# A change to a kernel

A Trainium2 kernel in Tile. Each change is traced through the code before it is run; then its result is given, and at the end why.

## The inputs

From the reference program:

~~~python
D_MODEL = 1024
BATCH = 1
SEQ = 1024
DEPTH = 1
CHUNK = 64
N_META = 16
EPS = 1e-6
ATT_HEADS = 8
ATT_KV_HEADS = 2
ATT_HEAD_DIM = 64
WINDOW = 128
WINDOW_CHUNKS = WINDOW // CHUNK
GLA_HEADS = 4
GLA_DK = 64
GLA_DV = 128
GLA_GATE_RANK = 16
GLA_GATE_TEMP = 16.0
D_FF = 2816
ATT_Q = ATT_HEADS * ATT_HEAD_DIM
ATT_KV = ATT_KV_HEADS * ATT_HEAD_DIM
GLA_QK = GLA_HEADS * GLA_DK
GLA_V = GLA_HEADS * GLA_DV
SPLITS = (ATT_Q, ATT_KV, ATT_KV, GLA_QK, GLA_QK, GLA_V, GLA_V, GLA_GATE_RANK, D_MODEL, D_MODEL)
D_IN = ATT_Q + 2 * ATT_KV + 2 * GLA_QK + 2 * GLA_V + GLA_GATE_RANK + 2 * D_MODEL
kernel_name = "hybrid_swa_sink_alibi_gla_macaron_meta"
_drawn_inputs = setup_inputs
def setup_inputs(seed: int = 0) -> dict:
    key = jax.random.key(seed)
    ks = jax.random.split(key, 24)
    f32 = jnp.float32
    def nrm(k, shape, scale):
        return jax.random.normal(k, shape, f32) * scale
    def gain(k, shape):
        return 1.0 + 0.02 * jax.random.normal(k, shape, f32)
    return {
        "x": nrm(ks[0], (BATCH, SEQ, D_MODEL), 1.0),
        "meta_tokens": nrm(ks[1], (N_META, D_MODEL), 1.0),
        "ffn1_norm": gain(ks[2], (DEPTH, D_MODEL)),
        "ffn1_w_gate": nrm(ks[3], (DEPTH, D_MODEL, D_FF), D_MODEL ** -0.5),
        "ffn1_w_up": nrm(ks[4], (DEPTH, D_MODEL, D_FF), D_MODEL ** -0.5),
        "ffn1_w_down": nrm(ks[5], (DEPTH, D_FF, D_MODEL), D_FF ** -0.5),
        "mix_norm": gain(ks[6], (DEPTH, D_MODEL)),
        "w_in": nrm(ks[7], (DEPTH, D_MODEL, D_IN), D_MODEL ** -0.5),
        "gla_gate_w": nrm(ks[8], (DEPTH, GLA_GATE_RANK, GLA_QK), GLA_GATE_RANK ** -0.5),
        "gla_gate_b": nrm(ks[9], (DEPTH, GLA_QK), 0.1),
        "gla_out_norm": gain(ks[10], (DEPTH, GLA_DV)),
        "att_sinks": nrm(ks[11], (DEPTH, ATT_HEADS), 1.0),
        "w_branch_att": nrm(ks[12], (DEPTH, ATT_Q, D_MODEL), ATT_Q ** -0.5),
        "w_branch_gla": nrm(ks[13], (DEPTH, GLA_V, D_MODEL), GLA_V ** -0.5),
        "w_out": nrm(ks[14], (DEPTH, D_MODEL, D_MODEL), D_MODEL ** -0.5),
        "ffn2_norm": gain(ks[15], (DEPTH, D_MODEL)),
        "ffn2_w_gate": nrm(ks[16], (DEPTH, D_MODEL, D_FF), D_MODEL ** -0.5),
        "ffn2_w_up": nrm(ks[17], (DEPTH, D_MODEL, D_FF), D_MODEL ** -0.5),
        "ffn2_w_down": nrm(ks[18], (DEPTH, D_FF, D_MODEL), D_FF ** -0.5),
        "final_norm": gain(ks[19], (D_MODEL,)),
    }
def setup_inputs(seed=0):
    import zlib
    import numpy as np
    out = dict(_drawn_inputs(seed))
    spreads = {}
    factors = {'ffn1_norm': 5.711,
     'mix_norm': 4.098,
     'gla_gate_b': 3.993,
     'gla_out_norm': 8.0,
     'att_sinks': 64.0,
     'ffn2_norm': 20.742,
     'final_norm': 8.045}
    for name, (base, spread) in spreads.items():
        noise = np.random.default_rng([zlib.crc32(name.encode()), seed]).standard_normal(out[name].shape)
        drawn = base * np.exp(spread * noise) if base else spread * noise
        out[name] = __import__('jax').numpy.asarray(drawn.astype(out[name].dtype))
    for name, factor in factors.items():
        out[name] = (out[name] * factor).astype(out[name].dtype)
    return out
~~~

## The kernel

This version passes the check below. Parts that the changes do not touch are left out, as marked.

~~~python
from contextlib import ExitStack
import concourse.bass as bass
import concourse.tile as tile
from concourse import mybir
from concourse.masks import make_identity
from concourse._compat import with_exitstack
F32 = mybir.dt.float32
F32R = mybir.dt.float32r
BF16 = mybir.dt.bfloat16
U32 = mybir.dt.uint32
I32 = mybir.dt.int32
AF = mybir.ActivationFunctionType
ALU = mybir.AluOpType
PSUM = bass.MemoryType.PSUM
P = 128
D = 1024
KT = D // P
# ... lines 18 to 33 left out
):
# ... lines 35 to 44 left out
        return psp.tile([P, 512], F32, tag="ps", name=name)
# ... lines 46 to 71 left out
    def mm(ps, wh, wl, xh, xl, between=()):
        n = len(wh)
        for k in range(n):
            if k < len(between):
                between[k]()
            nc.tensor.matmul(ps, wh[k], xh[k], start=(k == 0), stop=False)
            nc.tensor.matmul(ps, wh[k], xl[k], start=False, stop=False)
            nc.tensor.matmul(ps, wl[k], xh[k], start=False, stop=(k == n - 1))
# ... lines 80 to 82 left out
    class Weights:
        def __init__(self, ws, rs):
            self.ws, self.rs, self.i, self.j = ws, rs, 0, 0
        def raw(self, views, eng=None):
            pool = self.rs[self.j % len(self.rs)]
            self.j += 1
            raw = pool.tile([P, 1024], F32, tag="raw", name="raw")
            for rows, dst, src in views:
                (eng or nc.sync).dma_start(out=dst(raw[rows, :]), in_=src)
            return raw
        def cut(self, raw, cols=1024, eng=None, pinned=False):
# ... lines 94 to 103 left out
    ALLROWS = slice(0, P)
    def cols_view(w, c0, m=P, k=KT):
# ... lines 106 to 109 left out
    def ktiles(hl, m=P, k=KT):
# ... lines 111 to 113 left out
    NAMES = [n for _, _, n in PRODUCTS]
    WHERE = ((0, 0), (0, 0), (0, 1), (4, 1), (4, 1), (0, 1), (4, 0))
    WB = 512
# ... lines 117 to 120 left out
        return r_main.tile([P, 1024], F32, tag="raw", name="raw")
# ... lines 122 to 129 left out
    class Seven:
# ... lines 131 to 157 left out
        def plain_raw(self, views, raw=None):
            raw = raw or raw_tile()
            for rows, dst, src in views:
                nc.sync.dma_start(out=dst(raw[rows, :]), in_=src)
            return raw
        def plain_cut(self, raw, eng=None, whole=True):
            hi, lo = self.ring_tile("whi"), self.ring_tile("wlo")
            def cut(at, n):
                nc.scalar.copy(hi[:, at:at + n], raw[:, at:at + n])
                (eng or nc.vector).tensor_sub(lo[:, at:at + n], raw[:, at:at + n], hi[:, at:at + n].bitcast(F32))
            if not whole:
                return (hi, lo), [lambda at=at: cut(at, WB) for at in (0, WB)]
            cut(0, 2 * WB)
            return hi, lo
        def plain_weights(self, views, raw=None):
            return self.plain_cut(self.plain_raw(views, raw))
# ... lines 174 to 186 left out
        def token_sums(self, ub, between):
# ... lines 188 to 192 left out
            def cut(n, k, src):
                self.tops[n][k] = self.halves(self.operand(False, "tt"), src[k])
            for n, bs in (("T2", b22), ("T1", b11)):
                for k in range(4):
                    cut(n, k, bs)
                    between(n, k)
            def fourth(ks):
                for k in ks:
                    nc.vector.tensor_sub(b21[k], b21[k], b22[k])
                    cut("T4", k, b21)
            self.pending += [lambda k=k: cut("T3", k, b12) for k in range(4)] + [lambda k=k: fourth((k, k + 1)) for k in (0, 2)]
# ... lines 204 to 228 left out
        def pump(self):
            free = not self.pending
            if self.pending:
                self.pending.pop(0)()
# ... lines 233 to 235 left out
        def gate_up(self, f):
            raws = []
            for w in (self.wg, self.wu):
                raws.append(raw_tile() if f % 2 else self.ext_tile())
                nc.sync.dma_start(out=raws[-1].rearrange("p (k m) -> p k m", k=KT),
# ... lines 241 to 278 left out
        def inner_sums(self, bs):
# ... lines 280 to 296 left out
            def cut(n):
# ... lines 298 to 301 left out
            self.pending += [lambda k=k: sums(k) for k in range(2)] + [lambda n=n: cut(n) for n in ("T2", "T1", "T3", "T4")]
# ... lines 303 to 325 left out
        def inner_product(self, i, w, ps, first):
            h = WB // 2
            for k, (xh, xl) in enumerate(self.inner[PRODUCTS[i][2]]):
                wh, wl = w[:, k * P:k * P + P], w[:, h + k * P:h + k * P + P]
                for at, (y, z) in enumerate(((wh, xh), (wh, xl), (wl, xh))):
                    nc.tensor.matmul(ps, y, z, start=(first and k == 0 and at == 0), stop=(at == 2 and k == 1), skip_group_check=True)
        def two_features(self, f):
# ... lines 333 to 351 left out
            cut = self.inner_weights(gs[0].a["A12"], a12)
            h0, h1 = slice(0, q), slice(q, 2 * q)
            def inner(i):
# ... lines 355 to 358 left out
                self.inner_product(i, cut(i), ps[k], first)
# ... lines 360 to 374 left out
            def between():
                pump()
                if steps:
                    steps.pop(0)()
# ... lines 379 to 425 left out
        def down(self, h_src):
            self.h = [[None] * 2 for _ in range(KT)]
            AHEAD, LATE = 2, 4
            self.ts, old, coming = {}, [(m, c) for m in range(KT) for c in range(2)], []
# ... lines 430 to 436 left out
            for step in range(2 * NG):
                half = step % 2
                last = step == 2 * NG - 1
                for i, (r, c) in enumerate(WHERE):
# ... lines 441 to 450 left out
                    w = made.pop(0)
# ... lines 452 to 464 left out
                    if step and i in (1, 4):
                        if step > 1:
                            m, c, x = coming.pop(0)
                            nc.vector.tensor_add(self.h[m][c], self.h[m][c], x)
                        if old and not last:
                            m, c = old.pop(0)
# ... lines 471 to 484 left out
    class Group:
# ... lines 486 to 497 left out
        def product(self, i, w, ts, cols, which, turn):
# ... lines 499 to 503 left out
            for k, (x, c) in enumerate(zip(ts[PRODUCTS[i][2]], cols)):
                wh, wl = w[:, c:c + P], w[:, WB + c:WB + c + P]
                xh, xl = x if isinstance(x, tuple) else (x[:, 0:n], x[:, n:])
                for at, (y, z) in enumerate(((wh, xh), (wh, xl), (wl, xh))):
# ... lines 508 to 533 left out
    extra = [ffn1.operand(False, "rawx", F32)[:, 0:1024] for _ in range(2)]
# ... lines 535 to 542 left out
    def warm(n):
        for _ in range(n):
# ... lines 545 to 551 left out
    head_raws = [raw_tile() for _ in range(2)]
# ... lines 553 to 567 left out
    x_dram = dram.tile([2, KT, P, N1], F32, name="x_dram")
    CH = ((0, 0, 256), (0, 256, 264), (1, 0, 256), (1, 256, 264))
    ub = [[None] * KT, [None] * KT]
    B = [[None] * KT, [None] * KT]
    def square_x(t, w=P, eng=None):
        sqx = tmp.tile([P, 2 * TW], BF16, tag="t", name="sqx")[0:w, 0:D]
        a, to = xt[t][0:w, :], xs[0:w, t:t + 1]
# ... lines 575 to 579 left out
    def turn_x(q, m):
        c, c0, n = CH[q]
        sl = slice(m * P, (m + 1) * P)
# ... lines 583 to 594 left out
    def first_put(q, m, ps):
        c, c0, n = CH[q]
        if c0 == 0:
            ub[0][m], B[0][m] = ffn1.block("ub"), ffn1.operand(True, "tb")
        g, cols = vec[:, G1 + m:G1 + m + 1], slice(c0, c0 + n)
        hi, lo = B[0][m][:, cols], B[0][m][:, N1 + c0:N1 + c0 + n]
        nc.scalar.activation(hi, ps, AF.Copy, scale=g)
        nc.vector.scalar_tensor_tensor(lo, ps, g, hi.bitcast(F32), op0=ALU.mult, op1=ALU.subtract)
# ... lines 603 to 611 left out
        c, c0, n = CH[q]
        if c0 == 0:
            ub[1][m], B[1][m] = ffn1.block("ub"), ffn1.operand(False, "tb")
        raw = s_pool.tile([P, WB], F32, tag="s", name="xr")[:, 0:n]
# ... lines 616 to 627 left out
        c, c0, n = CH[q]
# ... lines 629 to 637 left out
        c, c0, n = CH[q]
# ... lines 639 to 647 left out
    def head_products(q, ws, hooks, both=False):
        c, c0, n = CH[q]
        pss = [bank(x)[:, 0:n] for x in ("pg", "pu")]
        at = 0
        for i, k in [(i, k) for k in range(KT) for i in range(2)] if both else [(i, k) for i in range(2) for k in range(KT)]:
# ... lines 653 to 655 left out
            wh, wl = [w[:, k * P:(k + 1) * P] for w in ws[i]]
            xh, xl = B[c][k][:, c0:c0 + n], B[c][k][:, N1 + c0:N1 + c0 + n]
            nc.tensor.matmul(pss[i], wh, xh, start=(k == 0), stop=False)
            nc.tensor.matmul(pss[i], wh, xl, start=False, stop=False)
            nc.tensor.matmul(pss[i], wl, xh, start=False, stop=(k == KT - 1))
        return pss
    def empty(f, q, pss):
        c, c0, n = CH[q]
# ... lines 664 to 667 left out
        c, c0, n = CH[q]
# ... lines 669 to 688 left out
    def cut(f, i, eng=None):
        return lambda: heads[f].append(ffn1.plain_cut(head_raws[2 * f + i], eng))
    def later():
        while behind:
            behind.pop(0)()
# ... lines 694 to 705 left out
    def emptied(f, q):
        return lambda: empty(f, q, done.pop((f, q)))
    def out_of(f, q):
        def go():
            rest = head_out(f, q, done.pop((f, q), None))
# ... lines 711 to 713 left out
    turned = [turn_x(0, m) for m in range(KT)]
    keeps = []
    for m in range(KT):
        keeps.append(first_put(0, m, turned[m]))
# ... lines 718 to 720 left out
    hooks = {
        (0, 0): {6: [cut(1, 0)], 9: keeps, 12: [do(square_x, 1, eng=v), cut(1, 1)]},
# ... lines 723 to 727 left out
        (1, 1): {4: [do(spread, 1)], 5: [emptied(0, 1)], 7: [do(spread, 2), do(spread, 3)],
                 **{8 + m: [put(2, m)] for m in range(KT)}},
        (2, 0): {2: [emptied(1, 1)], 3: [out_of(0, 0)], **{4 + m: [put(3, m)] for m in range(KT)}, 13: [out_of(1, 0)]},
# ... lines 731 to 753 left out
    def between(n, k):
        if (n, k) in (("T2", 1), ("T2", 3), ("T1", 2), ("T1", 3)):
            ends.pop(0)()
# ... lines 757 to 766 left out
    wo_dram = {x: dram.tile([4, P, 1024], F32, name=f"wo{x}") for _, x, _ in MIXED}
    FIRST = [NF - LAST + f for f in range(LAST)] + [0]
    gu_dram = {f: {x: dram.tile([P, 1024], F32, name=f"gu{f}{x}") for _, x, _ in MIXED} for f in FIRST}
# ... lines 770 to 813 left out
    class Spare:
# ... lines 815 to 819 left out
        def turn(self, free):
            self.now += 1
            for x in self.lanes:
                if x.job is None and self.jobs and x.at <= self.now:
                    what, of = self.jobs.pop(0)
# ... lines 825 to 845 left out
    sqs = [ffn1.operand(True, "sqs", F32) for _ in range(3)]
# ... lines 847 to 849 left out
    u_hi = [atile(f"uh{m}", F32R, act) for m in range(KT)]
    u_lo = [atile(f"ul{m}", F32R, act) for m in range(KT)]
# ... lines 852 to 856 left out
    h_dram = dram.tile([KT, P, S], F32, name="h_dram")
# ... lines 858 to 882 left out
    def scaled(m, c):
        u = ub[m][c]
        nc.vector.scalar_tensor_tensor(u, u, vec[:, GM + m:GM + m + 1], accs[c], op0=ALU.mult, op1=ALU.mult)
        for to, at, n in ((c * 512, 0, 512), (S + 8 * c, 512, NM // 2)):
            hi, lo = u_hi[m][:, to:to + n], u_lo[m][:, to:to + n]
# ... lines 888 to 898 left out
    for c in range(2):
        if c:
            more_sqs = [ffn1.operand(True, "sq2", F32) for _ in range(2)]
            sq2 += [x[:, i * N1:(i + 1) * N1] for x in more_sqs for i in range(2)]
        for m in range(KT):
# ... lines 904 to 920 left out
            if c == 0:
                if m:
                    add_square(0, m)
                if m in (1, 3):
                    hw[m // 2] = ktiles(wt.cut(raws[m // 2], eng=nc.gpsimd))
# ... lines 926 to 939 left out
        return singles[(bank_turn[0] - 1) // 2 % 2].tile([P, 512], F32, tag="ps", name=name)
    CH_T = [(0, 512), (512, 256), (768, 272)]
# ... lines 942 to 949 left out
    def run_late():
        while late:
            late.pop(0)()
    def ev_keep(dst, scale=None):
        def evac(ps, c0, n):
# ... lines 955 to 957 left out
        return evac
    def ev_tok(i):
        def evac(ps, c0, n):
# ... lines 961 to 974 left out
        return evac
    plain_evac = [ev_keep(gk_dram[0]), ev_keep(gk_dram[1]), ev_keep(gq_dram[0], 0.125), ev_keep(gq_dram[1], 0.125),
                  ev_keep(gr_dram[0])]
    def together(pairs, hooks=()):
        pss = [(i, c0, n, bank("pj")) for i, (c0, n) in pairs]
        for k in range(KT):
            if k in hooks:
                hooks[k]()
            for i, c0, n, ps in pss:
                wh, wl = [w[k] for w in hw[i]]
                xh, xl = u_hi[k][:, c0:c0 + n], u_lo[k][:, c0:c0 + n]
                nc.tensor.matmul(ps[:, 0:n], wh, xh, start=(k == 0), stop=False)
                nc.tensor.matmul(ps[:, 0:n], wh, xl, start=False, stop=False)
                nc.tensor.matmul(ps[:, 0:n], wl, xh, start=False, stop=(k == KT - 1))
        for i, c0, n, ps in pss:
            plain_evac[i](ps, c0, n)
    GR = 2 * NM
    def low_weights():
        raw = wt.raw(cols_view(w_in, C_GL, NM))
        w2 = w_main.tile([P, 1024], F32R, tag="w", name="w2", align_bytes=128)[:, 0:KT * 2 * NM].rearrange("p (k m) -> p k m", k=KT)
        rv = raw[:, 0:KT * NM].rearrange("p (k m) -> p k m", k=KT)
# ... lines 996 to 998 left out
    def low_rank(w2):
        for c0, n in CH_T:
            ps = bank("pj")
            for k in range(KT):
                nc.tensor.matmul(ps[0:2 * NM, 0:n], w2[:, k, :], u_hi[k][:, c0:c0 + n], start=(k == 0), stop=False)
                nc.tensor.matmul(ps[0:2 * NM, 0:n], w2[:, k, :], u_lo[k][:, c0:c0 + n], start=False, stop=(k == KT - 1))
# ... lines 1005 to 1008 left out
    def second_scales():
        for m in range(1, KT):
            add_square(1, m)
        dgs[1] = scales_of_half(1, bank("tot"))
    together([(0, CH_T[0]), (1, CH_T[0])], {k: (lambda k=k: scaled(k, 0)) for k in range(3, KT)})
    hw[2] = ktiles(wt.cut(raws[2]))
    together([(2, CH_T[0])], {4: second_scales})
    hw[3] = ktiles(wt.cut(raws[3]))
    together([(3, CH_T[0])], {4: lambda: scales_to_rows(1, (bank("rep"), bank("rep")), dgs[1])})
    for m in range(KT):
        scaled(m, 1)
    together([(i, ch) for i in range(2) for ch in CH_T[1:]])
    hw[4] = ktiles(wt.cut(wt.raw(plain_views[4])))
# ... lines 1022 to 1034 left out
    for k in range(4):
        nc.sync.dma_start(out=b12_dram[k, 0], in_=u_hi[k][:, 512:S].bitcast(F32))
        nc.sync.dma_start(out=b12_dram[k, 1], in_=u_lo[k][:, 512:S].bitcast(F32))
# ... lines 1038 to 1047 left out
    def halves_of(m, c):
        return u_hi[m][:, c * 512:(c + 1) * 512], u_lo[m][:, c * 512:(c + 1) * 512]
# ... lines 1050 to 1058 left out
    def q_views(i):
        return [(ALLROWS, lambda r, g=g: r.rearrange("p (k g d) -> p k g d", k=KT, g=2)[:, :, g, :], wq[:, :, g, i, :]) for g in range(2)]
# ... lines 1061 to 1067 left out
    def gate_out(m, i, c, x):
# ... lines 1069 to 1071 left out
        if m < KT:
# ... lines 1073 to 1091 left out
        ps = bank("z")[:, 0:n]
        nc.tensor.matmul(ps, gw[:, p * P:(p + 1) * P], glow[0:3 * GR, c0:c0 + n], start=True, stop=True)
        nc.scalar.activation(e, ps, AF.Abs, bias=bg)
        nc.vector.tensor_scalar(b, ps, bg, 0.0, op0=ALU.add, op1=ALU.min)
        yield
        nc.scalar.activation(e, e, AF.Exp, scale=-1.0)
        yield
        nc.scalar.activation(e, e, AF.Ln, bias=1.0)
        yield
        w = min(n, P)
        for a in range(0, n, w):
            nc.vector.tensor_tensor_scan(b[:, a:a + w], b[:, a:a + w], e[:, a:a + w], 0.0, op0=ALU.add, op1=ALU.subtract)
        if n == NM:
            nc.vector.tensor_scalar(e, b, -1.0, b[:, n - 1:n], op0=ALU.mult, op1=ALU.add)
            yield
            nc.scalar.activation(e, e, AF.Exp, scale=1.0 / 16.0)
            yield
            nc.vector.tensor_mul(e, k, e)
            nc.sync.dma_start(out=km_dram[p], in_=e)
            return
        q, d, f = [g8.block(x) for x in ("q", "d", "f")]
        nc.sync.dma_start(out=q, in_=gq_dram[p, :, c0:c0 + n])
        by = lambda t: t.rearrange("p (a b) -> p a b", b=P)
        at = lambda i: by(b)[:, :, i:i + 1].to_broadcast([P, n // P, P])
        nc.vector.tensor_tensor(by(d), at(P - 1), by(b), op=ALU.subtract)
        nc.vector.tensor_tensor(by(f), by(b), at(63), op=ALU.subtract)
        yield
        def out(x, src):
            nc.sync.dma_start(out=scaled_dram[x][p, :, c0:c0 + n], in_=src)
        nc.scalar.activation(e, b, AF.Exp, scale=1.0 / 16.0)
        nc.scalar.activation(d, d, AF.Exp, scale=1.0 / 16.0)
        nc.vector.tensor_copy(dec[p][:, c0 // P:(c0 + n) // P, :], by(e)[:, :, P - 1:P])
        yield
        nc.vector.tensor_mul(e, q, e)
        out("qi", e)
        nc.vector.tensor_mul(d, k, d)
        out("kd", d)
        nc.scalar.activation(b, f, AF.Exp, scale=1.0 / 16.0)
        nc.scalar.activation(f, f, AF.Exp, scale=-1.0 / 16.0)
        yield
        nc.vector.tensor_mul(q, q, b)
        out("qm", q)
        nc.vector.tensor_mul(k, k, f)
        out("km", k)
    pieces = [[(p, *CH_FR[0])] if c == 0 else [(p, *CH_FR[1]), (p, S, NM)] for p in range(2) for c in range(2)]
    AHEAD, cols = 2, [k * P for k in range(4)]
    g8.ring = [w_main] * 6
    group, follow = gate_weights(-4), gate_weights(-2)
    made = [group.weights(i) for i in range(AHEAD)]
    group.sums(nc.vector)
    manual = tc.manual_schedule(engines={nc.scalar.engine, nc.vector.engine, nc.tensor.engine})
    manual.__enter__()
    def load_q(i, c, x):
        nc.sync.dma_start(out=x, in_=q_dram[i, :, c * 512:(c + 1) * 512])
        return x
    later_parts = Spare([6], [Lane(ttile)], 2, 2)
    first_w = []
    for m in range(-4, 16, 2):
        if m == 14:
            wt.ws = [w_main]
            first_raws = [wt.raw(cols_view(w_in, c)) for c in (C_AK, C_AV)]
        if m == 10:
            later_parts.rest()
            q_raws = [load_q(i, 0, ttile("qr")) for i in range(4)]
        others = [decay(*x) for x in pieces.pop(0)] if m >= KT else []
        xs = {}
        for i in range(7):
            j = i + AHEAD
            if j < 7:
                made.append(group.weights(j))
            elif follow:
                made.append(follow.weights(j - 7))
                if j == 8:
                    follow.sums(nc.vector)
            gate_evac(m, i, group.product(i, made.pop(0), g8.tops, cols, 0, m), xs)
            if m == 14 and i > 4:
                first_w.append(wt.cut(first_raws[i - 5]))
            if m < KT:
                later_parts.turn(True)
            for o in others:
                next(o, None)
        group, follow = follow, gate_weights(m + 4) if m + 4 < 16 else None
    manual.__exit__(None, None, None)
# ... lines 1175 to 1189 stand in the diff
    right = ExitStack()
    qp = right.enter_context(tc.tile_pool(name="qp", bufs=1, side="right", reuse_waits="tile"))
    mix, att = ExitStack(), ExitStack()
    g_pool = mix.enter_context(tc.tile_pool(name="gp", bufs=3))
    ap_ = att.enter_context(tc.tile_pool(name="att", bufs=1, reuse_waits="tile"))
    MB = 18
    KB = P + MB
    W = 3 * 64 + MB
    qs = [qp.tile([P, 16, 256], F32R, tag="qs", name=f"qs{g}", bufs=2, align_bytes=128) for g in range(2)]
    kh = [ap_.tile([P, 8 * KB], F32R, name=f"kh{g}") for g in range(2)]
    kl = ap_.tile([P, 8 * KB], F32R, name="kl")
    vcat = ap_.tile([P, 8 * KB], F32, name="vcat")
    vz = [ap_.tile([P, 3, 7 * 64], F32R, name=f"vz{i}") for i in range(3)]
    bias = ap_.tile([P, 8, W], F32, name="bias")
    def blocks(t):
        return t.rearrange("p (a b) -> p a b", b=KB)
    zero = sml.tile([P, 64], F32, tag="zero", name="zero", bufs=1)
    nc.gpsimd.memset(zero, 0.0)
    for t in (kh[0], kh[1], kl, vcat):
        nc.gpsimd.tensor_copy(blocks(t)[:, :, NM:MB], zero[:, 0:8 * (MB - NM)].rearrange("p (a b) -> p a b", b=MB - NM))
    for t in vz:
        nc.gpsimd.tensor_copy(t[:, :, 320:384], zero.unsqueeze(1).to_broadcast([P, 3, 64]))
    def build_bias():
        sink = sml.tile([P, 8], F32, tag="sink", name="sink", bufs=1)
        nc.gpsimd.dma_start(out=sink, in_=att_sinks.rearrange("o h -> (o h)").partition_broadcast(P))
        for par in range(2):
            ndi = ap_.tile([P, 512], I32, tag="pt", name="ndi", bufs=6)[:, 0:W]
            nd = ap_.tile([P, 512], F32, tag="pt", name="nd", bufs=6)[:, 0:W]
            nb = P if par == 0 else 64
            nc.gpsimd.memset(ndi[:, nb:nb + MB], 0)
            nc.gpsimd.iota(ndi[:, 0:nb], pattern=[[-1, nb]], base=P, channel_multiplier=1)
            nc.gpsimd.iota(ndi[:, nb + MB:W], pattern=[[-1, W - MB - nb]], base=P - nb, channel_multiplier=1)
            nc.gpsimd.tensor_copy(nd, ndi)
            for c0, n in ((0, nb), (nb + MB, W - MB - nb)):
                nc.gpsimd.tensor_scalar(nd[64:P, c0:c0 + n], nd[64:P, c0:c0 + n], -64.0, None, op0=ALU.add)
            pos = ap_.tile([P, 512], F32, tag="pt", name="pos", bufs=6)[:, 0:W]
            nc.gpsimd.tensor_scalar(pos, nd, 0.0, 2.0, op0=ALU.max, op1=ALU.mult)
            nc.gpsimd.tensor_sub(nd, pos, nd)
            for ga in range(4):
                for hh in range(2):
                    hd, rows = 2 * ga + hh, slice(hh * 64, hh * 64 + 64)
                    b = bias[rows, par * 4 + ga, :]
                    nc.gpsimd.tensor_scalar(b, nd[rows, :], -8.0 * 2.0 ** -(hd + 1), None, op0=ALU.mult)
                    nc.gpsimd.tensor_scalar(b[:, nb + NM:nb + NM + 1], sink[rows, hd:hd + 1], 8.0, None, op0=ALU.mult)
                    nc.gpsimd.memset(b[:, nb + NM + 1:nb + MB], NEG)
    build_bias()
    def ev_k(ps, c0, n):
        fr, p0 = min(n, S - c0) // P, c0 // P
        parts = [(lambda t, p: blocks(t)[p, p0:p0 + fr, MB:KB], lambda p: ps[p, 0:fr * P].rearrange("p (a b) -> p a b", b=P))]
        if c0 + n == T:
            parts.append((lambda t, p: blocks(t)[p, :, 0:NM], lambda p: ps[p, n - NM:n].unsqueeze(1).to_broadcast([p.stop - p.start, 8, NM])))
        lo_, hi_ = slice(0, 64), slice(64, P)
        for dst, src in parts:
            for g, own, other in ((0, lo_, hi_), (1, hi_, lo_)):
                nc.scalar.copy(dst(kh[g], own), src(own))
                nc.scalar.copy(dst(kh[g], other), src(own))
                nc.vector.tensor_sub(dst(kl, own), src(own), dst(kh[g], own).bitcast(F32))
    def ev_v(ps, c0, n):
        fr, p0 = min(n, S - c0) // P, c0 // P
# ... lines 1249 to 1267 stand in the diff
    def values(j):
        b = j * KB
        ps = bank("vt")
        nc.tensor.transpose(ps[:, 0:P], vcat[:, b + MB:b + KB], ident)
        nc.tensor.transpose(ps[0:64 + MB, P:2 * P], vcat[:, b:b + MB + 64], ident)
        last = j == 7
        if not last:
            nc.tensor.transpose(ps[0:64 + MB, 2 * P:3 * P], vcat[:, b + MB + 64:b + KB + MB], ident)
        v = vz[j % 3]
        ne = 1 if last else 2
        def dst(rows, k, n, b0, step):
            return v.rearrange("p k (b d) -> p k b d", d=64)[rows, k:k + n, b0:b0 + step + 1:step, :]
        for rows, k, n in ((slice(0, P), 0, 1), (slice(0, 64 + MB), 1, ne)):
            src = ps[rows, k * P:(k + n) * P].rearrange("p (k b d) -> p k b d", b=2, d=64)
            nc.scalar.copy(dst(rows, k, n, 0, 3), src)
            nc.scalar.copy(dst(rows, k, n, 4, 2), src)
            nc.vector.tensor_sub(dst(rows, k, n, 1, 1), src, dst(rows, k, n, 0, 3).bitcast(F32))
    class Att:
        pass
    def scores(c):
        s = Att()
        j, par = c // 2, c % 2
        if c == 0:
            off, w = 0, 64 + MB
        elif c == 1:
            off, w = 0, KB
        else:
            off, w = ((j - 1) * KB + MB, W) if par == 0 else ((j - 1) * KB + MB + 64, W)
        s.w, s.c = w, c
        mx = sml.tile([P, 4], F32, tag="mx", name="mx")
        sm = sml.tile([P, 4], F32, tag="sm", name="sm")
        s.p = ap_.tile([P, 4, W], F32, tag="p", name="p", bufs=2)
        ps = [bank("sp"), bank("sp")]
        for n, (a, g) in enumerate([(a, g) for a in range(2) for g in range(2)] * 2):
            q = qs[g][:, c, a * P:(a + 1) * P]
            o = ps[g][:, a * 256:a * 256 + w]
            if n < 4:
                nc.tensor.matmul(o, q, kh[g][:, off:off + w], start=(a == 0), stop=False, skip_group_check=True)
            else:
                own = slice(g * 64, g * 64 + 64)
                nc.tensor.matmul(o, q[own], kl[own, off:off + w], start=False, stop=True, skip_group_check=True)
        for g in range(2):
            for a in range(2):
                ga = 2 * g + a
                nc.vector.tensor_tensor_reduce(
                    s.p[:, ga, 0:w], ps[g][:, a * 256:a * 256 + w], bias[:, par * 4 + ga, W - w:W], 1.0, -3.0e38,
                    op0=ALU.add, op1=ALU.max, accum_out=mx[:, ga:ga + 1])
        nc.vector.tensor_scalar(mx, mx, -0.125, None, op0=ALU.mult)
        for ga in range(4):
            s.last = nc.scalar.activation(s.p[:, ga, 0:w], s.p[:, ga, 0:w], AF.Exp, bias=mx[:, ga:ga + 1], scale=0.125, accum_out=sm[:, ga:ga + 1])
        nc.vector.reciprocal(sm, sm)
        for ga in range(4):
            nc.vector.tensor_scalar(s.p[:, ga, 0:w], s.p[:, ga, 0:w], sm[:, ga:ga + 1], None, op0=ALU.mult)
        return s
    def turn(s):
        c = s.c
        j, par = c // 2, c % 2
        if par == 0:
            kinds = ([(0, P, j - 1, 0)] if c else []) + [(s.w - 64 - MB, 64 + MB, j, 1)]
        else:
            kinds = ([(0, 64 + MB, j - 1, 2)] if c > 1 else [(0, MB, 0, 1)]) + [(s.w - P, P, j, 0)]
        s.parts = []
        for off, k, vj, vk in kinds:
            ps = bank("tp")
            for ga in range(4):
                nc.tensor.transpose(ps[0:k, ga * P:(ga + 1) * P], s.p[:, ga, off:off + k], ident)
            hi = ap_.tile([P, 512], F32R, tag="pt", name="pth", bufs=6)[0:k, :]
            lo = ap_.tile([P, 512], F32R, tag="pt", name="ptl", bufs=6)[0:k, :]
            split(hi, lo, ps[0:k, :])
            s.parts.append((hi, lo, vz[vj % 3][0:k, vk, :]))
    def attend(s):
        c = s.c
        po = bank("po")
        for g in range(2):
            ops = []
            for hi, lo, v in s.parts:
                cols = slice(g * 256, g * 256 + 256)
                ops += [(v[:, g * P:(g + 1) * P], hi[:, cols]), (v[:, 256 + g * 64:384 + g * 64], lo[:, cols])]
            for n, (a, b) in enumerate(ops):
                nc.tensor.matmul(po[:, g * 256:(g + 1) * 256], a, b, start=(n == 0), stop=(n == len(ops) - 1))
        t, u = ttile("t"), ttile("u")
        groups = ((0, slice(0, 64), slice(64, P)), (1, slice(64, P), slice(0, 64)))
        for g, own, other in groups:
            cols = slice(g * 256, g * 256 + 256)
            nc.scalar.copy(qs[0][own, c, :], po[own, cols])
            nc.scalar.copy(t[own, 0:256], po[other, cols])
        for g, own, other in groups:
            cols = slice(g * 256, g * 256 + 256)
            nc.vector.tensor_sub(u[own, 0:256], po[own, cols], qs[0][own, c, :].bitcast(F32))
        nc.vector.tensor_add(qs[1][:, c, :], u[:, 0:256], t[:, 0:256])
    slots = []
    for i in range(4):
        us = project_units(cols_view(w_in, C_GV + i * P), CH_T, ev_tok(i))
        slots += [us[0:1], us[1:3]]
    for i in range(1, 4):
        slots += [[u] for u in project_units(cols_view(w_in, C_GR + i * P), CH_FR, ev_keep(gr_dram[i]))]
    class Frames:
        def __init__(self, v):
            self.v = v
        def __getitem__(self, i):
            return self.v[:, i[1].start // 64:i[1].stop // 64, :]
    def branch_weights(state, views, k=4):
        raw = wt.raw(views)
        state["w"] = ktiles(wt.cut(raw, pinned=True), 2 * P, k)
    def branch_units(views, y, m0, load, evac, k=4, state=None):
        state = {} if state is None else state
        def unit(m, c0, n):
            if "w" not in state:
                state["w"] = ktiles(wt.cut(wt.raw(views)), 2 * P, k)
            wh, wl = state["w"]
            l = load(m0 + m, c0, n)
            ps = bank("br")
            mm(ps[:, 0:n], [t[:, m * P:(m + 1) * P] for t in wh], [t[:, m * P:(m + 1) * P] for t in wl],
               [t[:, c0:c0 + n] for t in y[0]], [t[:, c0:c0 + n] for t in y[1]])
            evac(ps, m0 + m, c0, n, l)
        return [lambda m=m, c=c: unit(m, *c) for c in CH_FR for m in range(2)]
    def load_a(m, c0, n):
        g = g_pool.tile([P, 512], F32, tag="g", name="ga")
        nc.sync.dma_start(out=g[:, 0:n], in_=gates[m, :, c0:c0 + n])
        return g[:, 0:n]
    def ev_a(ps, m, c0, n, g):
        nc.vector.tensor_mul(g, ps[:, 0:n], g)
        nc.sync.dma_start(out=gates[m, :, c0:c0 + n], in_=g)
    ya = [[Frames(q[:, :, i * 64:i * 64 + 64]) for i in range(4)] for q in qs]
    fill = []
    for m0 in range(0, KT, 2):
        views = [(slice(g * 64, g * 64 + 64), lambda r: r.rearrange("p (k m) -> p k m", k=4),
                  w_branch_att[g * 256:(g + 1) * 256, m0 * P:(m0 + 2) * P].rearrange("(i d) m -> d i m", d=64)) for g in range(2)]
        fill.append(branch_units(views, ya, m0, load_a, ev_a))
    fill = fill[0][0:2] + fill[1][0:2] + fill[0][2:4] + fill[1][2:4] + fill[2] + fill[3]
    slots += [[fill.pop(0), fill.pop(0)] for _ in range(2)]
    cur = scores(0)
# ... lines 1400 to 1405 stand in the diff
        if c < 15:
            nxt = scores(c + 1)
# ... lines 1408 to 1415 stand in the diff
            u()
        attend(cur)
        cur = nxt
    run_late()
    att.close()
    ybs = ExitStack()
    yb_pool = ybs.enter_context(tc.tile_pool(name="yb", bufs=8))
    gla = ExitStack()
    gp = gla.enter_context(tc.tile_pool(name="gla", bufs=2))
    def gtile(name, dt=F32):
        return gp.tile([P, T], dt, tag="b", name=name)
    ins = {}
    for p in range(2):
        for x, src in (("km", scaled_dram["km"][p]), ("qm", scaled_dram["qm"][p]), ("kd", scaled_dram["kd"][p]),
                       ("v", gv_dram[2 * p]), ("qi", scaled_dram["qi"][p]), ("w", gv_dram[2 * p + 1])):
            ins[x, p] = atile(f"g{x}{p}")
            nc.sync.dma_start(out=ins[x, p][:, 0:S], in_=src)
            if x == "kd":
                nc.sync.dma_start(out=ins[x, p][:, S:T], in_=km_dram[p])
    gvm = [gp.tile([NM, P], F32, name=f"gvm{i}", bufs=1) for i in range(4)]
    for i in range(4):
        nc.sync.dma_start(out=gvm[i], in_=gvm_dram[i])
    tri = gp.tile([P, P], F32, name="tri", bufs=1)
    nc.gpsimd.memset(tri, 1.0)
    nc.gpsimd.affine_select(out=tri, in_=tri, pattern=[[1, P]], compare_op=ALU.is_ge, fill=0.0, base=0, channel_multiplier=-1)
    attb = [[[gp.tile([P, P], F32, name=f"attb{p}{k}{i}", bufs=1) for i in range(2)] for k in range(2)] for p in range(2)]
    for t in [t for a in attb for b in a for t in b]:
        nc.gpsimd.memset(t, 0.0)
    ssq = gp.tile([P, 2, 8, 2], F32, name="ssq", bufs=1)
    yb = [[yb_pool.tile([P, S], F32R, tag="yb", name=f"yb{hl}{i}", align_bytes=128) for i in range(4)] for hl in "hl"]
    def by_pair(t, c0=0, n=P):
        return t[:, 0:S].rearrange("p (a b) -> p a b", b=P)[:, :, c0:c0 + n]
    class Gla:
        def __init__(self, p):
            self.p = p
            self.k, self.q, self.qi, self.kd = [ins[x, p] for x in ("km", "qm", "qi", "kd")]
            self.v = [ins["v", p], ins["w", p]]
            self.dec = dec[p]
        def begin(self):
            p, d = self.p, self.kd
            self.kt = gtile(f"kt{p}")
            pm = bank("km")
            nc.tensor.transpose(pm[0:NM, 0:P], d[:, S:T], ident)
            km = gp.tile([NM, P], F32, tag="km", name="km", bufs=2)
            nc.vector.tensor_copy(km, pm[0:NM, 0:P])
            for c0, n in CH_FR:
                pt = bank("kt")
                for i in range(4):
                    nc.tensor.transpose(pt[:, i * P:(i + 1) * P], d[:, c0 + i * P:c0 + (i + 1) * P], ident)
                nc.scalar.copy(self.kt[:, c0:c0 + n], pt)
            self.km = km
            self.o = [atile(f"o{2 * p + i}") for i in range(2)]
        def state(self):
            p, km = self.p, self.km
            self.st = gp.tile([P, P], F32, tag="st", name="st", bufs=4)
            kv_ps = bank("kv")
            for i in range(2):
                nc.tensor.matmul(kv_ps[i * 64:i * 64 + 64, 0:P], km[:, i * 64:i * 64 + 64], gvm[2 * p + i], start=True, stop=True)
            nc.vector.tensor_copy(self.st, kv_ps[:, 0:P])
        def products(self, j):
            c = j * P
            for i in range(2):
                rows = slice(i * 64, i * 64 + 64)
                ps = bank("at")
                nc.tensor.matmul(ps[:, 0:P], self.k[rows, c:c + P], self.q[rows, c:c + P], start=True, stop=True)
                nc.vector.copy_predicated(attb[self.p][j % 2][i], tri.bitcast(U32), ps[:, 0:P])
        def step(self, j):
            p, c = self.p, j * P
            pos = [bank("go")[:, 0:P] for _ in range(2)]
            for i in range(2):
                nc.tensor.matmul(pos[i], attb[p][j % 2][i], self.v[i][:, c:c + P], start=True, stop=False, skip_group_check=True)
            for i in range(2):
                rows = slice(i * 64, i * 64 + 64)
                nc.tensor.matmul(pos[i], self.qi[rows, c:c + P], self.st[rows, :], start=False, stop=True, skip_group_check=True)
            for i in range(2):
                po = pos[i]
                sq = gp.tile([P, P], F32, tag="sq", name="sq", bufs=2)
                nc.scalar.activation(sq[:, 0:P], po, AF.Square, accum_out=ssq[:, p, j, i:i + 1])
                nc.vector.tensor_copy(self.o[i][:, c:c + P], po)
            if j < 7:
# ... lines 1496 to 1501 left out
        def end(self, c):
            pairs = slice(4 * c, 4 * c + 4)
# ... lines 1504 to 1509 left out
    def out_gate(i, chunks):
        for c0, n in chunks:
# ... lines 1512 to 1525 left out
    for _ in range(4):
        fill.pop(0)()
    for g in heads:
        g.state()
    for j in range(8):
# ... lines 1531 to 1533 left out
        if j % 2 == 0 and len(fill) > 4:
            fill.pop(0)()
# ... lines 1536 to 1541 left out
    gla_views = [cols_view(w_branch_gla, m0 * P, 2 * P, 4) for m0 in range(0, KT, 2)]
    gla_states = [{} for _ in gla_views]
# ... lines 1544 to 1546 left out
    while fill:
        fill.pop(0)()
# ... lines 1549 to 1553 left out
    HALF = 512
# ... lines 1555 to 1558 left out
    h2_dram = dram.tile([2, KT, P, HALF], F32, name="h2_dram")
# ... lines 1560 to 1590 left out
    units = [branch_units(v, yb, 2 * i, load_b, ev_b, state=x) for i, (v, x) in enumerate(zip(gla_views, gla_states))]
# ... lines 1592 to 1601 left out
        ps = bank("tot")
# ... lines 1603 to 1618 left out
    ub = [[None] * KT, [None] * KT]
# ... lines 1620 to 1626 left out
    def finished(c, m, ps=None):
# ... lines 1628 to 1642 left out
        to = {"T1": "B11", "T3": "B12", "T2": "B22", "T4": "B21"}[name]
# ... lines 1644 to 1662 left out
    def first_tops(ks):
        for k in ks:
            rescale(k, 0)
        xs = [ffn2.operand(True, "tb") for _ in ks]
        for k, x in zip(ks, xs):
            tops["B11" if k < 4 else "B21"][k % 4] = x
            nc.scalar.copy(x[:, 0:HALF], ub[0][k])
        for k, x in zip(ks, xs):
# ... lines 1671 to 1685 left out
    for n, (i, k) in enumerate(steps):
        kind, _, name = STEPS[i]
        loads[n + AHEAD]()
        fresh = kind not in banks
        if fresh:
            banks[kind] = [bank(f"p{kind}") for _ in range(4)]
        w, x = cut_w.pop((i, k)), wtop[name, k]
        for j in range(4):
            wh, wl = w[:, j * P:(j + 1) * P], w[:, WB + j * P:WB + (j + 1) * P]
            for at, (y, z) in enumerate(((wh, x[:, 0:HALF]), (wh, x[:, HALF:2 * HALF]), (wl, x[:, 0:HALF]))):
# ... lines 1696 to 1699 left out
        while waiting and (i, k) in ((1, 0), (2, 0)):
            waiting.pop(0)()
# ... lines 1702 to 1732 left out
    def head_product(j, i, ps, first, between={}):
# ... lines 1734 to 1736 left out
        w = head_w.pop((j, i))
        for k, x in enumerate(tops[PRODUCTS[i][2]]):
            wh, wl, xh, xl = w[:, k * P:(k + 1) * P], w[:, WB + k * P:WB + (k + 1) * P], x[:, 0:HALF], x[:, HALF:]
            for at, (y, z) in enumerate(((wh, xh), (wh, xl), (wl, xh))):
# ... lines 1741 to 1744 left out
        return singles[1].tile([P, 512], F32, tag="ps", name=name)
# ... lines 1746 to 1749 left out
        hb.append(singles[0].tile([P, 512], F32, tag="ps", name="pb"))
# ... lines 1751 to 1755 left out
    for j in NH:
        ps = other_bank("pa")
        head_product(j, 1, ps, True, {0: lambda: scales_spread(accs[1], state["dg"])} if j == 0 else {})
        if j == 0:
            for m in range(4, KT):
# ... lines 1761 to 1772 left out
        ps = other_bank("pe")
# ... lines 1774 to 1785 left out
        ps = other_bank("pd")
# ... lines 1787 to 1820 left out
    def turned(t):
# ... lines 1822 to 1829 left out
    def products(t, half):
        c, at = t // 4, (t % 4) * P
        ps = bank("pd")
        for f in range(LAST):
            xh, xl = [mids[LAST * c + f][:, o + at:o + at + P] for o in (0, HALF)]
            wh, wl = [y[:, half * 512:half * 512 + 512] for y in ws[f]]
            nc.tensor.matmul(ps, xh, wh, start=(f == 0), stop=False)
            nc.tensor.matmul(ps, xh, wl, start=False, stop=False)
            nc.tensor.matmul(ps, xl, wh, start=False, stop=(f == LAST - 1))
# ... lines 1839 to 1842 left out
        for half, ps in enumerate(pss):
# ... lines 1844 to 1861 left out
    for t in (4, 5, 6, 7, 0, 1, 2, 3):
        if xt is None:
            pss = [products(t, half) for half in range(2)]
            xt = turned(t)
        else:
            xt = turned(t)
# ... lines 1868 to 1889 left out
~~~

## The check

Each version is built for the chip and then run in the instruction-level simulator with its race detector on. The run must end, and the outputs must be finite and agree with the reference within bounds. A version can fail by a data race, a semaphore race, a deadlock, NaN or inf, wrong values, a read of memory that it has not written, or a refusal by the build. The simulator fills memory that was never written with NaN and refuses most reads of bytes that still belong to an earlier tile. Tile gives a tile its slot at its first write; tiles of one tag take their slots in the order in which the code first writes them, while other ready work may be reordered; a deadlock over slots is found when the kernel is built.

## Change 1, to the kernel above

~~~diff
--- before.py
+++ after.py
@@ -1175,15 +1175,14 @@
     g7.close()
     r1.close()
     wt.ws = [w_main]
-    def project_units(views, chunks, evac, raw=None, cut=None, k0=0):
+    def project_units(views, chunks, evac, raw=None, cut=None):
         state = {}
         def unit(c0, n):
             if "w" not in state:
                 state["w"] = ktiles(cut or wt.cut(raw or wt.raw(views)))
             wh, wl = state["w"]
             ps = bank("pj")
-            turned = [[x[(k + k0) % KT] for k in range(KT)] for x in (wh, wl, u_hi, u_lo)]
-            mm(ps[:, 0:n], *turned[0:2], *[[t[:, c0:c0 + n] for t in x] for x in turned[2:4]])
+            mm(ps[:, 0:n], wh, wl, [t[:, c0:c0 + n] for t in u_hi], [t[:, c0:c0 + n] for t in u_lo])
             run_late()
             evac(ps, c0, n)
         return [lambda c=c: unit(*c) for c in chunks]
@@ -1249,19 +1248,20 @@
         nc.vector.tensor_copy(blocks(vcat)[:, p0:p0 + fr, MB:KB], ps[:, 0:fr * P].rearrange("p (a b) -> p a b", b=P))
         if c0 + n == T:
             nc.vector.tensor_copy(blocks(vcat)[:, :, 0:NM], ps[:, n - NM:n].unsqueeze(1).to_broadcast([P, 8, NM]))
-    def put_q(i, c, raw):
-        for g, own, other in ((0, slice(0, 64), slice(64, P)), (1, slice(64, P), slice(0, 64))):
+    def put_q(i, c, raw, groups=(0, 1)):
+        for g in groups:
+            own, other = slice(g * 64, g * 64 + 64), slice(64 - g * 64, P - g * 64)
             ch = slice(c * 8, c * 8 + 8)
             hi, src = qs[g][own, ch, i * 64:i * 64 + 64], raw[own, :].rearrange("p (a b) -> p a b", b=64)
             nc.scalar.copy(hi, src)
             nc.vector.tensor_sub(qs[g][other, ch, i * 64:i * 64 + 64], src, hi.bitcast(F32))
-    firsts = [project_units(None, [CH_T[0], CH_T[2], CH_T[1]], e, cut=w, k0=4) for e, w in zip((ev_k, ev_v), first_w)]
+    firsts = [project_units(None, [CH_T[0], CH_T[2], CH_T[1]], e, cut=w) for e, w in zip((ev_k, ev_v), first_w)]
     for k in range(4):
         for i, x in enumerate(halves_of(k, 1)):
             nc.sync.dma_start(out=x.bitcast(F32), in_=b12_dram[k, i])
+    firsts[0][0]()
     for i in range(4):
         put_q(i, 0, q_raws[i])
-    firsts[0][0]()
     firsts[1][0]()
     firsts[0][1]()
     firsts[1][1]()
@@ -1400,6 +1400,7 @@
     for u in (firsts[0][2], firsts[1][2]):
         u()
     values(0)
+    q_late = []
     for c in range(16):
         nxt = None
         turn(cur)
@@ -1408,8 +1409,10 @@
         if c < 4:
             q_raws.append(load_q(c, 1, g_pool.tile([P, 512], F32, tag="g", name="qr")))
         if 0 < c < 5:
+            q_late += [(c - 1, 1, q_raws[3 + c], (g,)) for g in range(2)]
+        for _ in range(min(len(q_late), 2 if c == 3 else 1)):
             with tc.issue_after(nxt.last.ins):
-                put_q(c - 1, 1, q_raws[3 + c])
+                put_q(*q_late.pop(0))
         if c % 2 == 0 and c < 14:
             values(c // 2 + 1)
         for u in slots[c]:
~~~

### Trace

1. Hunks in order.
 - Hunk 1: `project_units` loses `k0`, and `mm` takes `wh`, `wl`, `u_hi`, `u_lo` in natural k order. It touches bank tag "ps".
 - Hunk 2: `put_q` gains `groups=(0, 1)` and computes `own` and `other`. `firsts` loses `k0=4`. `firsts[0][0]()` moves ahead of the four `put_q(i, 0, ...)` calls. It touches `qs`, `kh`, `kl` and `q_raws`.
 - Hunk 3: a list `q_late` is created before the frame loop.
 - Hunk 4: the second-half `put_q` calls are queued as two per-group pieces each, and popped one per trip, or two at c == 3. It touches `qs[g][..., 8:16, ...]` and `g_pool` tag "g".

2. Hunk 1: does the sum over k change? Before, all four lists were rotated by the same k0, so each product paired equal k. Now k runs 0..7 in all four. `mm` sets `start=(k == 0)` on its first matmul and `stop=(k == n - 1)` on its last, n = 8. The same 24 products accumulate into one bank, and only the fp32 rounding order moves. Shapes stay `[:, c0:c0 + n]` with n at most 512, which fits a bank.

3. Does the new k order read the reloaded halves too early? The reload `nc.sync.dma_start(out=x.bitcast(F32), in_=b12_dram[k, i])` writes columns 512:1024 of `u_hi[k]` and `u_lo[k]` for k 0..3. `firsts[0][0]` uses CH_T[0] = (0, 512), which is disjoint. `firsts[0][1]` uses (768, 272), traced after the reload, so the tracked write-then-read dependence gives a wait. This closes as a matter of speed only.

4. `firsts[0][0]()` before `put_q`: who writes what it reads? The weights come from `first_w[0]`, cut at m == 14, i == 5. Its evacuation `ev_k(ps, 0, 512)` writes `kh` and `kl`, and never touches `qs` or `q_raws`. The `q_raws` tiles from `ttile("qr")` stay live one unit longer. The unit also calls `run_late()`; what `late` holds at that moment is in left-out lines. The printed `ev_k` takes no "t" tile, so nothing printed needs a slot held by `q_raws`.

5. `put_q` slices. For g = 0: own = 0:64, other = 64:128. For g = 1: own = 64:128, other = `slice(64 - 64, 128 - 64)` = 0:64. These equal the old tuples. Engines and dtypes are unchanged: ScalarE copy to F32R, then VectorE subtract with `hi.bitcast(F32)`. With the default groups, the first-half calls are as before and fill chunks 0:8 before `scores(0)`.

6. Now the queue, with the loop run by hand. Each piece is (i, 1, raw, (g,)). The body order is `turn(cur)`, then `nxt = scores(c + 1)`, then the load, then the append, then the pops.
 - c = 0: nothing appended, `min(0, 1)` = 0 pops.
 - c = 1: append i = 0 g0, g1; pop one (0, g0); 1 left.
 - c = 2: append i = 1 pair, 3; pop (0, g1); 2 left.
 - c = 3: append i = 2 pair, 4; pop two, (1, g0) and (1, g1); 2 left.
 - c = 4: append i = 3 pair, 4; pop (2, g0); 3 left.
 - c = 5: pop (2, g1); 2 left.
 - c = 6: pop (3, g0); 1 left.
 - c = 7: pop (3, g1); 0 left.
 All eight pieces do run, and `nxt` is not None at any of them.

7. Slots of tag "g" in `g_pool`, bufs=3: loads occur at c = 0, 1, 2, 3 for `q_raws[4..7]`. The fourth needs the slot of `q_raws[4]`, whose last reader is piece (0, g1), traced at c = 2, before the load at c = 3. `load_a` tiles first come in slots[14], since slots has 8 + 6 entries before the fill pairs. By then every piece has run. Whether `ev_tok` takes a "g" tile is in left-out lines. No slot cycle shows here.

8. `issue_after(nxt.last.ins)`: does it add a cycle? `s.last` is the last Exp of the scores just traced, on ScalarE. The block's ScalarE copy gets an edge behind an earlier-traced instruction. The edge points backward in trace order and closes without a cycle.

9. Is every piece traced before its first reader? The pieces write `ch = slice(8, 16)`. The first reader of chunk 8 is `scores(8)`, through `q = qs[g][:, c, a * P:(a + 1) * P]` with c = 8. It is called as `nxt = scores(c + 1)` at c = 7. By the end of trip 6, seven pieces have run. The missing one is (3, 1, q_raws[7], (1,)), popped at c = 7, after `scores(8)` within the same trip.

10. The bytes of the missing piece: `hi` is `qs[1][64:128, 8:16, 192:256]`, and the low part is `qs[1][0:64, 8:16, 192:256]`. In `scores(8)` at g = 1, a = 1, the matmul reads `qs[1][:, 8, 128:256]` over all 128 partitions, including columns 192:256. Is there any other writer? The first-half calls write chunks 0:8. `attend(cur)` writes `qs[0][own, c, :]` and `qs[1][:, c, :]` only at its own c, at most 6 before this point. So no write under this tile covers those bytes.

11. Could dependence tracking or reordering rescue it? The read is traced first, so the later `put_q` is a write-after-read and must wait for the matmul. It also sits inside `issue_after` of the last Exp of `scores(8)`, which depends on that matmul's scores. The read therefore precedes the write on every schedule. In the former code the last `put_q(3, 1, ...)` ran at c = 4, three trips ahead. The bytes hold either never-written memory or an earlier tile's leftovers, since `qs` was newly allocated in `qp`.

12. Weighing. Hunks 1 and 2 close; hunk 4 leaves chunk 8 of `qs[1]`, columns 192:256, unwritten when `scores(8)` reads it. That is certain on every schedule. Any NaN or wrong value would follow only from this read, so the forecast is a read of memory not written by its tile, met at the g = 1, a = 1 matmul of `scores(8)`.

Verdict before the run: it reads memory that it has not written, or goes out of bounds (chance of passing: 3 in 100).

### Result

The version read memory that it had not written, or went out of bounds.

~~~text
RuntimeError: Attempt to read data for sbuf tensor qs1_11304 (id: 1216) accessed memory that's potentially conflicting with
  - x_11131 (line 143, id: 1194)
~~~

## Trying a fix

Steps 9 and 10 found it: `qs1_11304` is `qs[1]`, and its unwritten bytes still belong to the earlier tile `x_11131`. All eight pieces must run by c = 6; one more pop at c = 4 supplies that and keeps the split per group.

~~~diff
--- before.py
+++ after.py
@@ -1411,5 +1411,5 @@
         if 0 < c < 5:
             q_late += [(c - 1, 1, q_raws[3 + c], (g,)) for g in range(2)]
-        for _ in range(min(len(q_late), 2 if c == 3 else 1)):
+        for _ in range(min(len(q_late), 2 if c in (3, 4) else 1)):
             with tc.issue_after(nxt.last.ins):
                 put_q(*q_late.pop(0))
~~~

The pops become 1, 1, 2, 2, 1, 1 for c = 1 to 6, eight in all, and the queue never runs short. The last piece is then traced before `scores(8)` at c = 7. Each raw tile of tag "g" is released no later than in the version that already built, so a new slot deadlock is unlikely. A second fault hidden behind the refused read, perhaps in a left-out line, is the remaining risk, and a small one. Chance of passing: 93 in 100.

The patched version passed the check.

The pass confirms that, with the last piece traced at c = 6, no read is refused and no slot deadlock arises; the patched version was not run on a chip. The patch cures the fault and keeps the per-group split. It gives up one trip of the spreading, since trip 4 now takes two pieces. An extra pop at c = 5 or c = 6 in its place would also empty the queue by trip 6. No run tested hunk 1 or 2 alone.

## Why change 1 failed

The deciding rule is the check's own: the simulator refuses most reads of bytes that still belong to an earlier tile, and this matmul's read is one of them. Tracked dependences follow trace order, so a write traced after the read waits for it. Before the change, whole `put_q` calls at c = 1 to 4 filled both groups well before chunk 8 was scored.

A chip would be harmed too (not run): the code shows chunk 8 scored with whatever bytes lay in columns 192:256 of `qs[1]` in place of queries.

The trace in hindsight. Steps 9 and 10 decided it: the pop count set against the trip in which `scores(8)` is traced, then the missing columns matched to the matmul's slice. Step 11 rightly ruled out a rescue by reordering. The message settles the doubt left there, whether the bytes were never written or an earlier tile's: they were an earlier tile's. Steps 4 and 7 leaned on left-out lines for `late` and `ev_tok`; the pass of the patched version shows no slot fault there in its schedule. No second fault showed.

To carry over. When writes are moved into a queue drained a few per loop trip, run the queue to empty and, for each piece, compare the trip of its pop with the trip that traces the first read of the bytes it writes. Where the two trips are the same, compare their order inside that trip.
